# A change to a kernel

A Trainium2 kernel in Tile. Each change is traced through the code before it is run; then its result is given, and at the end why.

## The inputs

From the reference program:

~~~python
D_MODEL = 1024
BATCH = 1
SEQ = 1024
DEPTH = 1
MEM_LEN = 256
N_HEADS_MLA = 8
QK_NOPE_DIM = 64
QK_ROPE_DIM = 32
QK_HEAD_DIM = QK_NOPE_DIM + QK_ROPE_DIM
V_HEAD_DIM = 64
Q_LORA_RANK = 3 * D_MODEL // 8
KV_LORA_RANK = D_MODEL // 4
MLA_WIDTH = N_HEADS_MLA * V_HEAD_DIM
CONV_WIDTH = D_MODEL // 2
CONV_K = 3
N_HEADS_MEM = 4
MEM_HEAD_DIM = 128
MEM_WIDTH = N_HEADS_MEM * MEM_HEAD_DIM
N_BRANCH = 3
ROPE_BASE = 10000.0
Q_BLOCK = 128
EPS = 1e-6
IN_SIZES = (Q_LORA_RANK, KV_LORA_RANK, QK_ROPE_DIM,
            CONV_WIDTH, CONV_WIDTH, CONV_WIDTH,
            MEM_WIDTH,
            MLA_WIDTH, CONV_WIDTH, MEM_WIDTH,
            N_BRANCH * D_MODEL)
IN_WIDTH = sum(IN_SIZES)
kernel_name = 'hybrid_mla_shortconv_memxattn_encoder'
_drawn_inputs = setup_inputs
def setup_inputs(seed: int = 0) -> dict:
    key = jax.random.key(seed)
    ks = jax.random.split(key, 24)
    def nrm(k, shape, scale):
        return jax.random.normal(k, shape, jnp.float32) * scale
    def gain(k, shape):
        return 1.0 + 0.1 * jax.random.normal(k, shape, jnp.float32)
    x = nrm(ks[0], (BATCH, SEQ, D_MODEL), 1.0)
    mem = nrm(ks[1], (BATCH, MEM_LEN, D_MODEL), 1.0)
    offset = jax.random.randint(ks[2], (BATCH, 1), 0, 1024, dtype=jnp.int32)
    positions = jnp.arange(SEQ, dtype=jnp.int32)[None, :] + offset
    return {
        'x': x,
        'mem': mem,
        'positions': positions,
        'norm_g': gain(ks[3], (DEPTH, D_MODEL)),
        'w_in': nrm(ks[4], (DEPTH, D_MODEL, IN_WIDTH), D_MODEL ** -0.5),
        'b_gate': nrm(ks[5], (DEPTH, N_BRANCH * D_MODEL), 0.1),
        'q_norm_g': gain(ks[6], (DEPTH, Q_LORA_RANK)),
        'w_uq': nrm(ks[7], (DEPTH, Q_LORA_RANK, N_HEADS_MLA * QK_HEAD_DIM), Q_LORA_RANK ** -0.5),
        'kv_norm_g': gain(ks[8], (DEPTH, KV_LORA_RANK)),
        'w_ukv': nrm(ks[9], (DEPTH, KV_LORA_RANK, N_HEADS_MLA * (QK_NOPE_DIM + V_HEAD_DIM)), KV_LORA_RANK ** -0.5),
        'q_head_g': gain(ks[10], (DEPTH, QK_HEAD_DIM)),
        'k_head_g': gain(ks[11], (DEPTH, QK_HEAD_DIM)),
        'conv_w': nrm(ks[12], (DEPTH, CONV_K, CONV_WIDTH), CONV_K ** -0.5),
        'conv_b': nrm(ks[13], (DEPTH, CONV_WIDTH), 0.1),
        'mem_norm_g': gain(ks[14], (DEPTH, D_MODEL)),
        'w_mkv': nrm(ks[15], (DEPTH, D_MODEL, 2 * MEM_WIDTH), D_MODEL ** -0.5),
        'mem_q_g': gain(ks[16], (DEPTH, MEM_HEAD_DIM)),
        'mem_k_g': gain(ks[17], (DEPTH, MEM_HEAD_DIM)),
        'w_br_attn': nrm(ks[18], (DEPTH, MLA_WIDTH, D_MODEL), MLA_WIDTH ** -0.5),
        'w_br_conv': nrm(ks[19], (DEPTH, CONV_WIDTH, D_MODEL), CONV_WIDTH ** -0.5),
        'w_br_mem': nrm(ks[20], (DEPTH, MEM_WIDTH, D_MODEL), MEM_WIDTH ** -0.5),
        'w_out': nrm(ks[21], (DEPTH, D_MODEL, D_MODEL), D_MODEL ** -0.5),
    }
def setup_inputs(seed=0):
    import zlib
    import numpy as np
    out = dict(_drawn_inputs(seed))
    spreads = {}
    factors = {'b_gate': 4.716,
     'q_norm_g': 8.0,
     'kv_norm_g': 8.0,
     'q_head_g': 8.0,
     'k_head_g': 8.0,
     'mem_norm_g': 8.0,
     'mem_q_g': 8.0,
     'mem_k_g': 8.0,
     'conv_b': 6.672}
    for name, (base, spread) in spreads.items():
        noise = np.random.default_rng([zlib.crc32(name.encode()), seed]).standard_normal(out[name].shape)
        drawn = base * np.exp(spread * noise) if base else spread * noise
        out[name] = __import__('jax').numpy.asarray(drawn.astype(out[name].dtype))
    for name, factor in factors.items():
        out[name] = (out[name] * factor).astype(out[name].dtype)
    return out
~~~

## The kernel

This version passes the check below. Parts that the changes do not touch are left out, as marked.

~~~python
from contextlib import ExitStack
import numpy as np
import concourse.bass as bass
import concourse.tile as tile
from concourse import mybir
from concourse.masks import make_identity
F32 = mybir.dt.float32
F32R = mybir.dt.float32r
I32 = mybir.dt.int32
AF = mybir.ActivationFunctionType
ALU = mybir.AluOpType
AX = mybir.AxisListType
PSUM = bass.MemoryType.PSUM
P = 128
S = 1024
D = 1024
TB = S // P
KT = D // P
M = 256
H = 8
DN, DR, DH, DV = 64, 32, 96, 64
QL, KL = 384, 256
HM, DM = 4, 128
EPS = 1e-6
MAGIC = 12582912.0
NB = 256
# ... lines 27 to 38 left out
class K:
# ... lines 40 to 43 left out
    def split(self, raw, hi, lo, eng="P", eng_lo=None):
        nc = self.nc
        eng_lo = eng_lo or eng
        if eng == "P":
            nc.gpsimd.tensor_scalar(out=hi, in0=raw, scalar1=1.0, scalar2=1.0, op0=ALU.mult, op1=ALU.mult)
        elif eng == "A":
            nc.scalar.copy(hi, raw)
        else:
            nc.vector.tensor_copy(hi, raw)
        e = nc.gpsimd if eng_lo == "P" else nc.vector
        e.tensor_tensor(out=lo, in0=raw, in1=hi.bitcast(F32), op=ALU.subtract)
    def evac(self, ps, hi, lo, scale=None):
        nc = self.nc
        if scale is None:
            nc.scalar.copy(hi, ps)
            nc.vector.tensor_tensor(out=lo, in0=ps, in1=hi.bitcast(F32), op=ALU.subtract)
        else:
            nc.scalar.activation(out=hi, in_=ps, func=AF.Copy, scale=scale)
            nc.vector.scalar_tensor_tensor(out=lo, in0=ps, scalar=scale, in1=hi.bitcast(F32), op0=ALU.mult, op1=ALU.subtract)
# ... lines 63 to 67 left out
    def mm3(self, out, lh, ll, rh, rl, f, e):
        mm = self.nc.tensor.matmul
        mm(out, lh, rh, start=f, stop=False)
        mm(out, lh, rl, start=False, stop=False)
        mm(out, ll, rh, start=False, stop=e)
    def pool(self, st, name, bufs=1, side="left", **k):
        return st.enter_context(self.tc.tile_pool(name=name, bufs=bufs, side=side, reuse_waits="tile", **k))
    def psum(self, st, name):
        return st.enter_context(self.tc.tile_pool(name=name, bufs=1, space=PSUM, reuse_waits="tile"))
    def run(self):
        tc, nc, a = self.tc, self.nc, self.a
        with ExitStack() as st:
            const = self.pool(st, "const")
            dram = st.enter_context(tc.tile_pool(name="dram", bufs=1, space=bass.MemoryType.DRAM))
            self.const = const
            self.ident = const.tile([P, P], F32, name="ident")
# ... lines 84 to 93 stand in the diff
                d[n] = dram.tile([P, 4, S], F32, name="d_" + n)
            for n in ("oc", "om", "oa"):
                for x in "hl":
                    d[n + x] = dram.tile([P, 4, S], F32, name="d_%s%s" % (n, x))
# ... lines 98 to 128 stand in the diff
        v.tensor_scalar_mul(t, ang, 4097.0)
        v.tensor_tensor(out=hi, in0=t, in1=ang, op=ALU.subtract)
        v.tensor_tensor(out=hi, in0=t, in1=hi, op=ALU.subtract)
        v.tensor_tensor(out=lo, in0=ang, in1=hi, op=ALU.subtract)
        flat = lambda x: x.rearrange("p a t c -> p (a t c)")
        h_, n_, f_ = flat(hl), flat(n2), flat(f2)
        for i, part in enumerate(reversed(_turn_parts())):
            v.tensor_scalar(out=n_, in0=h_, scalar1=part, scalar2=MAGIC, op0=ALU.mult, op1=ALU.add)
# ... lines 137 to 154 left out
        for i in range(2):
# ... lines 156 to 159 left out
            v.tensor_tensor(out=self.tabs[:, i, 1, :, 0, :], in0=t, in1=g2, op=ALU.mult)
            v.tensor_tensor(out=self.tabs[:, i, 1, :, 1, :], in0=sn, in1=g1, op=ALU.mult)
    def phase1(self, sr):
        tc, nc, a, d = self.tc, self.nc, self.a, self.d
        v, gp = nc.vector, nc.gpsimd
        with ExitStack() as st:
            wp = self.pool(st, "wu")
            wk = self.pool(st, "wk0")
# ... lines 168 to 174 stand in the diff
            wl = wlp.tile([P, KT, 672], F32R, name="wl")
            wkh = wp.tile([P, 2, 1024], F32R, name="wkh")
            wkl = wp.tile([P, 2, 1024], F32R, name="wkl")
            wqh = wp.tile([P, 3, 768], F32R, name="wuqh")
            wql = wp.tile([P, 3, 768], F32R, name="wuql")
            ones = wp.tile([1, P], F32, name="ones")
            gp.memset(ones, 1.0)
            X, HN, LT, KN, QN = {}, {}, {}, {}, {}
            def load_x(tb):
# ... lines 184 to 190 stand in the diff
                nc.scalar.copy(dst, t[:, :n])
            def stA(tb):
                ts = slice(tb * P, (tb + 1) * P)
                x = X.pop(tb)
                st1 = wk.tile([P, 2], F32, name="st1", bufs=3)
                xs = wk.tile([P, D], F32, name="xs")
                nc.scalar.activation(out=xs, in_=x, func=AF.Square, accum_out=st1[:, 0:1])
                self.rstd(st1[:, 1:2], st1[:, 0:1], D)
                if tb == 0:
                    v.tensor_scalar_mul(xs, x, st1[:, 1:2])
                else:
                    v.scalar_tensor_tensor(out=xs, in0=x, scalar=st1[:, 1:2], in1=gb, op0=ALU.mult, op1=ALU.mult)
                for g in range(2):
                    tr = ps.tile([P, 4, P], F32, name="tr", bufs=3)
                    for j in range(4):
                        kt = 4 * g + j
                        nc.tensor.transpose(tr[:, j, :], xs[:, kt * P:(kt + 1) * P], self.ident)
# ... lines 208 to 214 stand in the diff
                ts = slice(tb * P, (tb + 1) * P)
                pq = ps.tile([P, QL], F32, name="pq")
                pk = ps.tile([P, KL + DR], F32, name="pk")
                for kt in range(KT):
                    h_, l_ = self.hh[:, kt, ts], self.hl[:, kt, ts]
                    f, e = kt == 0, kt == KT - 1
# ... lines 221 to 231 stand in the diff
                self.rstd(s[:, 2:4], s[:, 0:2], 1.0)
                v.scalar_tensor_tensor(out=ls[:, :QL], in0=pq, scalar=s[:, 2:3], in1=gl[:, :QL], op0=ALU.mult, op1=ALU.mult)
                v.scalar_tensor_tensor(out=ls[:, QL:], in0=pk[:, :KL], scalar=s[:, 3:4], in1=gl[:, QL:], op0=ALU.mult, op1=ALU.mult)
                HN[tb] = (ls, kro, s[:, 4:5])
            def stC(tb):
                ls = HN[tb][0]
                hi = wk.tile([P, 5, P], F32R, name="lath")
                lo = wk.tile([P, 5, P], F32R, name="latl")
                for c0, n in ((0, 3), (3, 2)):
                    tr = ps.tile([P, 4, P], F32, name="tr", bufs=3)
                    for j in range(n):
                        nc.tensor.transpose(tr[:, j, :], ls[:, (c0 + j) * P:(c0 + j + 1) * P], self.ident)
                    self.evac(tr[:, :n, :], hi[:, c0:c0 + n, :], lo[:, c0:c0 + n, :])
                LT[tb] = (hi, lo)
# ... lines 246 to 254 left out
                pv = ps.tile([P, 4, 2, DV], F32, name="mm", bufs=3)
# ... lines 256 to 260 left out
                pk = ps.tile([P, H, DN], F32, name="mm", bufs=3)
                for k in range(2):
                    self.mm3(pk, hi[:, 3 + k, :], lo[:, 3 + k, :], wkh[:, k, :512], wkl[:, k, :512], k == 0, k == 1)
                kn = KN[tb] = wk.tile([P, H, DH], F32, name="kn")
# ... lines 265 to 273 left out
                qn = QN[tb] = wk.tile([P, H, DH], F32, name="qn")
# ... lines 275 to 277 left out
                    pq = ps.tile([P, 4, DH], F32, name="mm", bufs=3)
# ... lines 279 to 281 left out
                    sq = wk.tile([P, 4, DH], F32, name="qsq")
# ... lines 283 to 288 left out
                rb = wk.tile([P, H, DR], F32, name="rb")
# ... lines 290 to 295 left out
            def stE(tb):
                ts = slice(tb * P, (tb + 1) * P)
                for src, dst, i in ((KN.pop(tb), d["k"], 1), (QN.pop(tb), d["q"], 0)):
                    for g in range(2):
                        tr = ps.tile([P, 4, P], F32, name="tr", bufs=3)
                        for j in range(4):
                            nc.tensor.transpose(tr[:DH, j, :], src[:, 4 * g + j, :], self.ident)
                        t = wk.tile([DH, 4, 2, P], F32R, name="qkt", bufs=2)
                        self.evac(tr[:DH], t[:, :, 0, :], t[:, :, 1, :], self.hg[:, i:i + 1])
                        for x in range(2):
                            nc.sync.dma_start(dst[4 * g:4 * g + 4, :, x, ts].rearrange("h d s -> d h s"), t[:, :, x, :].bitcast(F32))
            def load_w(src, hi, lo, n, e1="P", e2="P", q=None):
                raw = wk.tile([P, D], F32, name="raw", bufs=4)
# ... lines 309 to 364 stand in the diff
    def dense(self, items):
        nc = self.nc
        wp = self.wp
# ... lines 368 to 381 stand in the diff
        split(0)
# ... lines 383 to 393 stand in the diff
            for hf in range(2):
                c = slice(hf * 512, hf * 512 + 512)
                o = self.ps.tile([P, 512], F32, name="mm", bufs=3)
                for k in range(KT):
                    w1, w2 = wh[:, k * P:(k + 1) * P], wl[:, k * P:(k + 1) * P]
                    mm(o, w1, self.hh[:, k, c], start=k == 0, stop=False)
                    yield
                    mm(o, w1, self.hl[:, k, c], start=False, stop=False)
                    yield
                    mm(o, w2, self.hh[:, k, c], start=False, stop=k == KT - 1)
                    if k == KT - 1:
                        fin(hf, c, o)
                    yield
        return body
    def pull(self, n=10 ** 9):
        for _ in range(n):
            try:
                next(self.gen)
            except StopIteration:
                return
            self.pulled += 1
    def pull_to(self, n):
        self.pull(n - self.pulled)
    def conv_items(self, wk):
        nc, a, d, v = self.nc, self.a, self.d, self.nc.vector
        items = []
        for c in range(4):
# ... lines 421 to 438 left out
            def f_g(hf, cs, o, T=T, c=c):
                t = T["t"]
                if hf == 0:
                    T["sg"] = wk.tile([P, S], F32, name="csg", bufs=1)
                sg = T["sg"]
                nc.scalar.activation(out=sg[:, cs], in_=o, func=AF.Sigmoid)
                v.tensor_tensor(out=sg[:, cs], in0=o, in1=sg[:, cs], op=ALU.mult)
                v.tensor_tensor(out=t[:, cs], in0=t[:, cs], in1=sg[:, cs], op=ALU.mult)
                if hf == 1:
                    oh = wk.tile([P, S], F32R, name="coh", bufs=1)
                    ol = wk.tile([P, S], F32R, name="col", bufs=1)
                    self.split(t, oh, ol, "A", "V")
# ... lines 451 to 457 stand in the diff
        items = []
        for c in range(4):
# ... lines 460 to 472 stand in the diff
        items = []
        for f in range(8):
            for b in range(3):
# ... lines 476 to 486 stand in the diff
        v = nc.vector
        with ExitStack() as sm:
            mp = self.pool(sm, "mp", side="right")
            mt = M // P
            self.mk = [mp.tile([P, HM, M], F32R, name="mk" + x) for x in "hl"]
            self.mv = [mp.tile([P, mt, HM * DM], F32R, name="mv" + x) for x in "hl"]
            with ExitStack() as s2:
                self.ps = self.psum(s2, "ps1")
                with ExitStack() as s3:
                    wk = self.pool(s3, "wk1", side="right")
                    conv = self.conv_items(wk)
                    mkv = self.mkv_items(wk)
# ... lines 499 to 504 stand in the diff
                    self.pull_to(192)
                    self.mem_norm(wk)
                    self.pull_to(816)
                    self.mem_kv_a(wk)
                    self.pull_to(864)
                    self.mem_kv_b(wk)
                    self.pull_to(950)
                    wq = self.pool(sm, "wqm")
                    wq_t = [wq.tile([P, KT, 512], F32R, name="wq" + x) for x in "hl"]
# ... lines 514 to 527 stand in the diff
        nc.sync.dma_start(gb, a["mem_norm_g"].partition_broadcast(P))
        for t_ in range(M // P):
            ts = slice(t_ * P, (t_ + 1) * P)
            x = wk.tile([P, D], F32, name="mx")
            nc.sync.dma_start(x, a["mem"][ts, :])
            xs = wk.tile([P, D], F32, name="mxs")
            s1 = wk.tile([P, 2], F32, name="ms1", bufs=2)
# ... lines 535 to 538 left out
            for g in range(2):
                tr = self.ps.tile([P, 4, P], F32, name="tr1", bufs=1)
# ... lines 541 to 545 left out
    def mkv_items(self, wk):
# ... lines 547 to 550 left out
        items = []
        for kt in range(KT):
            def body(wh, wl, kt=kt):
                f, e = kt == 0, kt == KT - 1
                for t_ in range(M // P):
                    ts = slice(t_ * P, (t_ + 1) * P)
                    for lhs, w, s_, e_ in ((self.mh, wh, f, False), (self.mh, wl, False, False), (self.ml, wh, False, e)):
# ... lines 558 to 564 stand in the diff
        for t_ in range(M // P):
            self.evac(self.pm[t_][:, 1, :], self.mv[0][:, t_, :], self.mv[1][:, t_, :])
            kn = wk.tile([P, HM, DM], F32, name="mkn", bufs=2)
            self.head_norm(wk, kn, self.pm[t_][:, 0, :].rearrange("p (h d) -> p h d", d=DM), HM, DM)
            self.mkn.append(kn)
    def mem_kv_b(self, wk):
        nc = self.nc
        for t_ in range(M // P):
            ts = slice(t_ * P, (t_ + 1) * P)
            tr = self.ps.tile([P, 4, P], F32, name="tr1", bufs=1)
# ... lines 575 to 586 left out
    def mem_attn(self, st, wq):
        tc, nc, a, d = self.tc, self.nc, self.a, self.d
        v, ps = nc.vector, self.ps
        mt = M // P
        sc = DM ** -0.5
        wk = self.pool(st, "wk3", bufs=2, side="right")
        QN, QT, PR, PT = {}, {}, {}, {}
        def q(tb):
            ts = slice(tb * P, (tb + 1) * P)
            pq = ps.tile([P, 512], F32, name="mm", bufs=3)
            for kt in range(KT):
                self.mm3(pq, self.hh[:, kt, ts], self.hl[:, kt, ts], wq[0][:, kt, :], wq[1][:, kt, :], kt == 0, kt == KT - 1)
            QN[tb] = wk.tile([P, HM, DM], F32, name="qn")
            self.head_norm(wk, QN[tb], pq.rearrange("p (h d) -> p h d", d=DM), HM, DM)
        def qt(tb):
            tr = ps.tile([P, 4, P], F32, name="tr", bufs=2)
# ... lines 603 to 627 left out
                tr = ps.tile([P, 2, mt, P], F32, name="tr", bufs=2)
# ... lines 629 to 632 left out
        def o(blk):
            bs = slice(blk * NB, (blk + 1) * NB)
            pts = PT.pop(blk)
            for g in range(2):
# ... lines 637 to 639 left out
                ob = wk.tile([P, 2, NB], F32, name="om", bufs=1)
                po = ps.tile([P, 2, NB], F32, name="po")
                for hh in range(2):
                    h = 2 * g + hh
                    for k in range(mt):
                        vh, vl = (x[:, k, h * DM:(h + 1) * DM] for x in self.mv)
                        self.mm3(po[:, hh, :], vh, vl, pts[g][0][:, hh, k, :], pts[g][1][:, hh, k, :], k == 0, k == mt - 1)
                v.tensor_tensor(out=ob, in0=po, in1=gm, op=ALU.mult)
                oh = wk.tile([P, 2, NB], F32R, name="omh", bufs=1)
                ol = wk.tile([P, 2, NB], F32R, name="oml", bufs=1)
                self.split(ob, oh, ol)
                nc.sync.dma_start(d["omh"][:, gs, bs], oh.bitcast(F32))
                nc.sync.dma_start(d["oml"][:, gs, bs], ol.bitcast(F32))
# ... lines 653 to 659 stand in the diff
            if i and i % 2 == 0:
                o(i // 2 - 1)
            qt(i)
            self.pull(10)
            sm(i)
        self.pull(30)
        t(TB - 1)
        self.pull(15)
        o(TB // 2 - 1)
    def mla(self, st, sh):
        tc, nc, a, d = self.tc, self.nc, self.a, self.d
        v, ps = nc.vector, self.ps
# ... lines 672 to 675 left out
        wk = self.pool(st, "wk5", bufs=2, side="right")
        HD, PR, PT = {}, {}, {}
        cur = {}
        def load(h):
            if h >= H:
                return
            q = kp.tile([DH, 2, S], F32R, name="q")
            k = kp.tile([DH, 2, S], F32R, name="k")
            vv = kp.tile([P, TB, 2 * DV], F32R, name="v")
            nc.sync.dma_start(q.bitcast(F32), d["q"][h])
            nc.sync.dma_start(k.bitcast(F32), d["k"][h])
            nc.sync.dma_start(vv.bitcast(F32), d["v"][:, :, h, :])
            HD[h] = (q, k, vv)
# ... lines 689 to 711 left out
                tr = ps.tile([P, 4, P], F32, name="tr", bufs=2)
# ... lines 713 to 717 left out
        def pv(u):
            h, blk = divmod(u, NBLK)
            bs = slice(blk * NB, (blk + 1) * NB)
            vv = HD[h][2]
            pth, ptl = PT.pop(u)
            po = ps.tile([P, NB], F32, name="po")
            for kb in range(TB):
                nc.tensor.matmul(po, vv[:, kb, :], pth[:, kb, :], start=kb == 0, stop=False)
                nc.tensor.matmul(po, vv[:, kb, :], ptl[:, kb, :], start=False, stop=kb == TB - 1)
# ... lines 727 to 735 stand in the diff
            v.tensor_tensor(out=o[a0:a0 + 64, bs], in0=po[a0:a0 + 64, :], in1=tmp[a0:a0 + 64, :], op=ALU.add)
            if od == 1:
# ... lines 738 to 748 stand in the diff
        sm(0)
        for i in range(N):
            if i % TB == TB - 4 and i // TB >= 1:
# ... lines 752 to 876 stand in the diff
    import concourse.bacc as bacc
    from concourse.bass_utils import run_bass_kernel_spmd
    nc = bacc.Bacc("TRN2", target_bir_lowering=False, num_devices=1)
    arrays, aps = {}, {}
    for name, arr in layout(inputs).items():
        assert arr.shape == _SHAPES[name]
        arrays["in_" + name] = arr
# ... lines 884 to 890 left out
~~~

## The check

Each version is built for the chip and then run in the instruction-level simulator with its race detector on. The run must end, and the outputs must be finite and agree with the reference within bounds. A version can fail by a data race, a semaphore race, a deadlock, NaN or inf, wrong values, a read of memory that it has not written, or a refusal by the build. The simulator fills memory that was never written with NaN and refuses most reads of bytes that still belong to an earlier tile. Tile gives a tile its slot at its first write; tiles of one tag take their slots in the order in which the code first writes them, while other ready work may be reordered; a deadlock over slots is found when the kernel is built.

## Change 1, to the kernel above

~~~diff
--- before.py
+++ after.py
@@ -84,10 +84,10 @@
             make_identity(nc, self.ident)
             self.nhalf = const.tile([P, 8], F32, name="nhalf")
             nc.gpsimd.memset(self.nhalf, -0.5)
-            self.hg = const.tile([DH, 2], F32, name="hg")
-            self.bg = const.tile([P, 24], F32, name="bg")
-            self.cw = const.tile([P, 4, 4], F32, name="cw")
-            self.mg = const.tile([P, 2], F32, name="mg")
+            sm = self.small = const.tile([P, 132], F32, name="small")
+            self.gc, self.bg = sm[:, 0:8], sm[:, 8:32]
+            self.cw = sm[:, 32:48].rearrange("p (c k) -> p c k", k=4)
+            self.mg, self.hg = sm[:, 48:50], sm[:DH, 50:52]
             d = self.d = {}
             d["r"] = dram.tile([8, P, 3, S], F32, name="d_r")
             for n in ("ga", "gm"):
@@ -98,31 +98,28 @@
             for n in "qk":
                 d[n] = dram.tile([H, DH, 2, S], F32, name="d_" + n)
             d["v"] = dram.tile([P, TB, H, 2 * DV], F32, name="d_v")
-            with ExitStack() as sh:
+            self.st = st
+            self.s_o = st.enter_context(ExitStack())
+            with ExitStack() as s2:
+                sh = st.enter_context(ExitStack())
                 hp = self.pool(sh, "hT")
                 self.hh = hp.tile([P, KT, S], F32R, name="hh")
                 self.hl = hp.tile([P, KT, S], F32R, name="hl")
-                with ExitStack() as s2:
-                    self.phase1(s2)
-                    self.phase2(s2, sh)
+                self.phase1(st)
+                self.phase2(s2, sh)
             self.phase3(st)
-    def rope_tables(self, pool):
+    def rope_tables(self, pool, big):
         nc, a, v = self.nc, self.a, self.nc.vector
         sh = [P, TB, 16]
         self.tabs = pool.tile([P, 2, 2, TB, 2, 16], F32, name="tabs")
         pos = pool.tile([P, TB], I32, name="pos")
-        nc.scalar.dma_start(pos, a["positions"])
-        inv = pool.tile([P, 16], F32, name="inv")
-        nc.scalar.dma_start(inv, a["inv_freq"].partition_broadcast(P))
-        gr = pool.tile([P, 2, DR], F32, name="gr")
-        nc.scalar.dma_start(gr[:, 0, :], a["q_head_g"][DN:].partition_broadcast(P))
-        nc.scalar.dma_start(gr[:, 1, :], a["k_head_g"][DN:].partition_broadcast(P))
+        nc.sync.dma_start(pos, a["positions"])
+        inv = self.small[:, 52:68]
+        gr = self.small[:, 68:132].rearrange("p (i d) -> p i d", d=DR)
         posf = pool.tile([P, TB], F32, name="posf")
         v.tensor_copy(posf, pos)
         ang, t = (pool.tile(sh, F32, name="r%d" % i) for i in range(2))
-        hl = pool.tile([P, 2, TB, 16], F32, name="rhl")
-        n2 = pool.tile([P, 2, TB, 16], F32, name="rn")
-        f2 = pool.tile([P, 2, TB, 16], F32, name="rf")
+        hl, n2, f2 = (big[:, i * 256:(i + 1) * 256].rearrange("p (a t c) -> p a t c", a=2, c=16) for i in range(3))
         hi, lo = hl[:, 0], hl[:, 1]
         f, n = f2[:, 0], n2[:, 0]
         v.tensor_tensor(out=ang, in0=posf.unsqueeze(2).broadcast_to(sh), in1=inv.unsqueeze(1).broadcast_to(sh), op=ALU.mult)
@@ -168,7 +165,6 @@
             sl = st.enter_context(ExitStack())
             wlp = self.pool(sl, "wlat", side="right")
             ps = self.psum(st, "ps0")
-            gc = wp.tile([P, KT], F32, name="gc")
             gb = wp.tile([P, D], F32, name="gb")
             gl = wp.tile([P, QL + KL], F32, name="gl")
             wh = wlp.tile([P, KT, 672], F32R, name="wh")
@@ -184,7 +180,7 @@
                 X[tb] = wk.tile([P, D], F32, name="raw", bufs=4)
                 for hf in range(2):
                     c = slice(hf * 512, hf * 512 + 512)
-                    (nc.sync if hf else nc.scalar).dma_start(X[tb][:, c], a["x"][tb * P:(tb + 1) * P, c])
+                    nc.sync.dma_start(X[tb][:, c], a["x"][tb * P:(tb + 1) * P, c])
             def bcast(dst, row, n):
                 t = ps.tile([P, 512], F32, name="mm", bufs=3)
                 nc.tensor.matmul(t[:, :n], ones, row, start=True, stop=True)
@@ -208,7 +204,7 @@
                     if tb == 0:
                         for j in range(4):
                             kt = 4 * g + j
-                            self.evac(tr[:, j, :], self.hh[:, kt, ts], self.hl[:, kt, ts], gc[:, kt:kt + 1])
+                            self.evac(tr[:, j, :], self.hh[:, kt, ts], self.hl[:, kt, ts], self.gc[:, kt:kt + 1])
                     else:
                         self.evac(tr, self.hh[:, 4 * g:4 * g + 4, ts], self.hl[:, 4 * g:4 * g + 4, ts])
             def stB(tb):
@@ -221,11 +217,11 @@
                     for lhs, w, s_, e_ in ((h_, wh, f, False), (h_, wl, False, False), (l_, wh, False, e)):
                         nc.tensor.matmul(pq, lhs, w[:, kt, :QL], start=s_, stop=e_)
                         nc.tensor.matmul(pk, lhs, w[:, kt, QL:], start=s_, stop=e_)
-                kro = wk.tile([P, 4, DR], F32, name="kro", bufs=2)
+                kro = wk.tile([P, 4, DR], F32, name="kro", bufs=3)
                 kp = kro[:, 0, :]
                 nc.scalar.copy(kp, pk[:, KL:])
                 s = wk.tile([P, 5], F32, name="st2", bufs=3)
-                ls = wk.tile([P, QL + KL], F32, name="ls")
+                ls = wk.tile([P, QL + KL], F32, name="ls", bufs=2)
                 nc.scalar.activation(out=ls[:, :QL], in_=pq, func=AF.Square, scale=QL ** -0.5, accum_out=s[:, 0:1])
                 nc.scalar.activation(out=ls[:, QL:], in_=pk[:, :KL], func=AF.Square, scale=KL ** -0.5, accum_out=s[:, 1:2])
                 nc.scalar.activation(out=kro[:, 1, :], in_=kp, func=AF.Square, accum_out=s[:, 4:5])
@@ -309,56 +305,55 @@
                 (q or nc.sync).dma_start(raw[:, :n], src)
                 self.split(raw[:, :n], hi, lo, e1, e2)
             load_x(0)
-            nc.scalar.dma_start(gc, a["norm_gc"])
-            rows = [wk.tile([P, D], F32, name="raw", bufs=4) for _ in range(2)]
-            nc.scalar.dma_start(rows[0][0:1, :], a["norm_g"].unsqueeze(0))
-            nc.scalar.dma_start(rows[1][0:1, :QL], a["q_norm_g"].unsqueeze(0))
-            nc.scalar.dma_start(rows[1][0:1, QL:QL + KL], a["kv_norm_g"].unsqueeze(0))
+            nc.sync.dma_start(self.small, a["small"])
             stA(0)
-            self.rope_tables(wp)
+            split = ["AV", "PP", "AV", "AV", "PP", "AV", "AV", "AP"]
             for kt in range(KT):
-                load_w(a["w_lat"][:, kt, :], wh[:, kt, :], wl[:, kt, :], 672, "A", "V" if kt % 2 else "P")
-                if kt == 0:
-                    for c in range(2):
-                        bcast(gb[:, c * 512:c * 512 + 512], rows[0][0:1, c * 512:c * 512 + 512], 512)
-                    bcast(gl[:, :QL], rows[1][0:1, :QL], QL)
-                    bcast(gl[:, QL:], rows[1][0:1, QL:QL + KL], KL)
+                load_w(a["w_lat"][:, kt, :], wh[:, kt, :], wl[:, kt, :], 672, *split[kt])
                 if kt == 3:
                     load_x(1)
+            rows = [wk.tile([P, H, DH], F32, name=n).rearrange("p h d -> p (h d)") for n in ("kn", "qn")]
+            for c in range(2):
+                nc.sync.dma_start(rows[c][0:1, :512], a["norm_g"].unsqueeze(0)[:, c * 512:c * 512 + 512])
+                bcast(gb[:, c * 512:c * 512 + 512], rows[c][0:1, :512], 512)
+            stB(0)
+            stA(1)
+            rows = [wk.tile([P, H, DH], F32, name=n).rearrange("p h d -> p (h d)") for n in ("kn", "qn")]
+            nc.sync.dma_start(rows[0][0:1, :640], a["lat_g"].unsqueeze(0))
+            bcast(gl[:, :QL], rows[0][0:1, :QL], QL)
+            bcast(gl[:, QL:], rows[0][0:1, QL:QL + KL], KL)
             load_x(2)
-            nc.gpsimd.memset(self.hg[DN:, :], 1.0)
-            nc.sync.dma_start(self.hg[:DN, 0:1], a["q_head_g"][:DN].unsqueeze(1))
-            nc.sync.dma_start(self.hg[:DN, 1:2], a["k_head_g"][:DN].unsqueeze(1))
+            self.rope_tables(wp, wk.tile([P, H, DH], F32, name="qn").rearrange("p h d -> p (h d)"))
             for k in range(2):
                 load_w(a["w_ukv"][:, k, :], wkh[:, k, :], wkl[:, k, :], 1024, "A", "P")
             for k in range(3):
                 load_w(a["w_uq"][:, k, :], wqh[:, k, :], wql[:, k, :], 768, "A", "P")
-            for t in range(TB):
-                if t + 3 < TB:
-                    load_x(t + 3)
-                if 0 <= t - 1:
-                    stC(t - 1)
+            for t in range(1, TB):
+                if t + 2 < TB:
+                    load_x(t + 2)
+                if t == 1:
+                    stC(0)
                 if t + 1 < TB:
                     stA(t + 1)
                 stB(t)
-                if 0 <= t - 1:
-                    stD(t - 1)
-                if 0 <= t - 2:
-                    stE(t - 2)
-            nc.sync.dma_start(self.bg, a["b_gate"])
-            nc.sync.dma_start(self.cw, a["conv_wb"])
-            nc.sync.dma_start(self.mg[:, 0:1], a["mem_q_g"].unsqueeze(1))
-            nc.sync.dma_start(self.mg[:, 1:2], a["mem_k_g"].unsqueeze(1))
+                if t >= 2:
+                    stD(t - 2)
+                    stC(t - 1)
+                if t >= 3:
+                    stE(t - 3)
             sl.close()
             self.wp = self.pool(sr, "wst", side="right")
             self.ps = ps
             self.items = self.gate_items("gm", 20)
+            self.items[0]["eng"] = self.items[1]["eng"] = "AV"
             self.gen = self.dense(self.items)
             self.pulled = 0
+            stD(TB - 2)
             stC(TB - 1)
-            stE(TB - 2)
+            stE(TB - 3)
             self.pull(12)
             stD(TB - 1)
+            stE(TB - 2)
             self.pull(36)
             stE(TB - 1)
             self.pull(24)
@@ -368,14 +363,14 @@
         raws, ws = {}, {}
         def load(i):
             if i < len(items):
-                raws[i] = wp.tile([P, 1024], F32, name="wraw", bufs=3)
-                nc.sync.dma_start(raws[i], items[i][0])
+                raws[i] = wp.tile([P, 1024], F32, name="wraw", bufs=2)
+                nc.sync.dma_start(raws[i], items[i]["src"])
         def split(i):
             if i < len(items):
-                dst = items[i][2] if len(items[i]) > 2 else None
+                dst = items[i].get("dst")
                 if dst is None:
                     dst = (wp.tile([P, 1024], F32R, name="whi", bufs=2), wp.tile([P, 1024], F32R, name="wlo", bufs=2))
-                self.split(raws.pop(i), dst[0], dst[1])
+                self.split(raws.pop(i), dst[0], dst[1], *items[i].get("eng", "P"))
                 ws[i] = dst
         load(0)
         load(1)
@@ -383,11 +378,11 @@
         i = -1
         while i + 1 < len(items):
             i += 1
+            split(i + 1)
             load(i + 2)
-            split(i + 1)
             wh, wl = ws.pop(i)
-            if items[i][1] is not None:
-                yield from items[i][1](wh, wl)
+            if "body" in items[i]:
+                yield from items[i]["body"](wh, wl)
     def feat(self, fin):
         def body(wh, wl):
             mm = self.nc.tensor.matmul
@@ -451,7 +446,7 @@
                     nc.sync.dma_start(d["och"][:, c], oh.bitcast(F32))
                     nc.sync.dma_start(d["ocl"][:, c], ol.bitcast(F32))
             for base, fin in ((4, f_c), (8, f_u), (0, f_b), (16, f_g)):
-                items.append((a["w_feat"][base + c], self.feat(fin)))
+                items.append(dict(src=a["w_feat"][base + c], body=self.feat(fin)))
         return items
     def gate_items(self, name, base):
         nc, a, d, v = self.nc, self.a, self.d, self.nc.vector
@@ -460,13 +455,13 @@
             T = {}
             def fin(hf, cs, o, T=T, c=c):
                 if hf == 0:
-                    T["sg"] = self.wp.tile([P, S], F32, name="sg", bufs=2)
+                    T["sg"] = self.wp.tile([P, S], F32, name="sg", bufs=3)
                 sg = T["sg"]
                 nc.scalar.activation(out=sg[:, cs], in_=o, func=AF.Sigmoid)
                 v.tensor_tensor(out=sg[:, cs], in0=o, in1=sg[:, cs], op=ALU.mult)
                 if hf == 1:
                     nc.sync.dma_start(d[name][:, c, :], sg)
-            items.append((a["w_feat"][base + c], self.feat(fin)))
+            items.append(dict(src=a["w_feat"][base + c], body=self.feat(fin)))
         return items
     def r_items(self):
         nc, a, d = self.nc, self.a, self.d
@@ -476,11 +471,11 @@
                 T = {}
                 def fin(hf, cs, o, T=T, f=f, b=b):
                     if hf == 0:
-                        T["sg"] = self.wp.tile([P, S], F32, name="sg", bufs=2)
+                        T["sg"] = self.wp.tile([P, S], F32, name="sg", bufs=3)
                     nc.scalar.activation(out=T["sg"][:, cs], in_=o, func=AF.Identity, bias=self.bg[:, b * 8 + f:b * 8 + f + 1])
                     if hf == 1:
                         nc.sync.dma_start(d["r"][f, :, b, :], T["sg"])
-                items.append((a["w_feat"][24 + b * 8 + f], self.feat(fin)))
+                items.append(dict(src=a["w_feat"][24 + b * 8 + f], body=self.feat(fin)))
         return items
     def phase2(self, st, sh):
         tc, nc, a, d = self.tc, self.nc, self.a, self.d
@@ -499,6 +494,8 @@
                     items = self.items
                     items += conv[:3]
                     for i, it in enumerate(conv[3:]):
+                        if 0 < i <= 8:
+                            it["eng"] = "AV"
                         items.append(it)
                         if i < 8:
                             items.append(mkv[i])
@@ -514,14 +511,58 @@
                     for i, it in enumerate(self.gate_items("ga", 12)):
                         items.append(it)
                         dst = [t[:, 2 * i:2 * i + 2, :].rearrange("p a b -> p (a b)") for t in wq_t]
-                        items.append((a["w_qmem"][:, 2 * i:2 * i + 2, :].rearrange("p a b -> p (a b)"), None, dst))
+                        items.append(dict(src=a["w_qmem"][:, 2 * i:2 * i + 2, :].rearrange("p a b -> p (a b)"), dst=dst))
                     items += self.r_items()
+                    items += self.br_items()
                     self.pull_to(1248)
             self.ps = self.psum(st, "ps2")
             self.mem_attn(sm, wq_t)
         with ExitStack() as sm:
             self.mla(sm, sh)
-        self.pull()
+    def br_items(self):
+        nc, a, d, v = self.nc, self.a, self.d, self.nc.vector
+        order = [(g, b, n) for g in range(4) for b, n in ((1, "oc"), (2, "om"), (0, "oa"))]
+        todo = [(2 * g + x, b) for g, b, _ in order for x in range(2)]
+        sigs, acc = {}, {}
+        def ahead(n):
+            while n > len(sigs) and todo:
+                f, b = todo.pop(0)
+                t = self.wp.tile([P, S], F32, name="sg", bufs=3)
+                nc.sync.dma_start(t, d["r"][f, :, b, :])
+                nc.scalar.activation(out=t, in_=t, func=AF.Sigmoid)
+                sigs[f, b] = t
+        items = []
+        for g, b, n in order:
+            def body(wh, wl, g=g, b=b, n=n):
+                mm = nc.tensor.matmul
+                rh, rl = self.o[n]
+                for x in range(2):
+                    f = 2 * g + x
+                    ahead(2)
+                    sig = sigs.pop((f, b))
+                    if b == 1:
+                        acc[f] = self.accp.tile([P, S], F32, name="acc", bufs=2)
+                    for hf in range(2):
+                        c = slice(hf * 512, hf * 512 + 512)
+                        o = self.ps.tile([P, 512], F32, name="mm", bufs=3)
+                        for k in range(4):
+                            w1, w2 = (w[:, x * 512 + k * P:x * 512 + (k + 1) * P] for w in (wh, wl))
+                            mm(o, w1, rh[:, k, c], start=k == 0, stop=False)
+                            yield
+                            mm(o, w1, rl[:, k, c], start=False, stop=False)
+                            yield
+                            mm(o, w2, rh[:, k, c], start=False, stop=k == 3)
+                            if k == 3:
+                                if b == 1:
+                                    v.tensor_tensor(out=acc[f][:, c], in0=o, in1=sig[:, c], op=ALU.mult)
+                                else:
+                                    v.tensor_tensor(out=sig[:, c], in0=o, in1=sig[:, c], op=ALU.mult)
+                                    v.tensor_tensor(out=acc[f][:, c], in0=acc[f][:, c], in1=sig[:, c], op=ALU.add)
+                                if b == 0:
+                                    self.split(acc[f][:, c], self.yh[:, f, c], self.yl[:, f, c], "A", "V")
+                            yield
+            items.append(dict(src=a["w_br"][g, b], body=body))
+        return items
     def mem_norm(self, wk):
         nc, a, v = self.nc, self.a, self.nc.vector
         gb = wk.tile([P, D], F32, name="mgb")
@@ -558,7 +599,7 @@
                         for hf in range(2):
                             nc.tensor.matmul(self.pm[t_][:, hf, :], lhs[:, kt, ts], w[:, hf * 512:hf * 512 + 512], start=s_, stop=e_)
                             yield
-            items.append((a["w_mkv"][:, kt, :], body))
+            items.append(dict(src=a["w_mkv"][:, kt, :], body=body))
         return items
     def mem_kv_a(self, wk):
         self.mkn = []
@@ -653,7 +694,7 @@
                 self.pull(6)
         for i in range(TB):
             q(i)
-            self.pull(6)
+            self.pull(6 if i else 20)
             if i:
                 t(i - 1)
                 self.pull(10)
@@ -727,9 +768,7 @@
             pr, od = divmod(h, 2)
             if od == 0 and blk == 0:
                 cur["o"] = wk.tile([P, S], F32, name="o", bufs=1)
-                cur["ga"] = wk.tile([P, S], F32, name="ga", bufs=1)
-                nc.sync.dma_start(cur["ga"], d["ga"][:, pr, :])
-            o, ga = cur["o"], cur["ga"]
+            o = cur["o"]
             a0, b0 = (0, 64) if od == 0 else (64, 0)
             tmp = wk.tile([P, NB], F32, name="otmp")
             nc.scalar.copy(tmp[a0:a0 + 64, :], po[b0:b0 + 64, :])
@@ -738,11 +777,15 @@
                 gp = nc.gpsimd
                 oh = wk.tile([P, NB], F32R, name="oah")
                 ol = wk.tile([P, NB], F32R, name="oal")
-                gp.tensor_tensor(out=o[:, bs], in0=o[:, bs], in1=ga[:, bs], op=ALU.mult)
+                ga = wk.tile([P, NB], F32, name="ga")
+                nc.sync.dma_start(ga, d["ga"][:, pr, bs])
+                gp.tensor_tensor(out=o[:, bs], in0=o[:, bs], in1=ga, op=ALU.mult)
                 self.split(o[:, bs], oh, ol)
                 nc.sync.dma_start(d["oah"][:, pr, bs], oh.bitcast(F32))
                 nc.sync.dma_start(d["oal"][:, pr, bs], ol.bitcast(F32))
         N = H * TB
+        r_end = 1248 + 24 * 48
+        IR, IB = 50, 55
         load(0)
         self.pull(36)
         load(1)
@@ -752,125 +795,96 @@
                 load(i // TB + 1)
             if i + 1 < N:
                 sm(i + 1)
-            self.pull(15)
+            if i <= IR:
+                self.pull_to(r_end - (r_end - self.pulled) * (IR - i) // (IR + 1 - i))
+            elif i >= IB:
+                self.pull_to(r_end + 48 - (r_end + 48 - self.pulled) * (N - 1 - i) // (N - i))
             if i % nj == 0 and i:
                 pv(i // nj - 1)
             t(i)
+            if i == IR:
+                sh.close()
+                self.open_out()
+        self.pull(12)
         pv(N // nj - 1)
-    def feat3(self, out, wh, wl, rh, rl, nk):
-        mm = self.nc.tensor.matmul
-        for k in range(nk):
-            f, e = k == 0, k == nk - 1
-            w1, w2 = wh[:, k * P:(k + 1) * P], wl[:, k * P:(k + 1) * P]
-            for w, r, s_, e_ in ((w1, rh, f, False), (w1, rl, False, False), (w2, rh, False, e)):
-                for hf in range(2):
-                    c = slice(hf * 512, hf * 512 + 512)
-                    mm(out[:, c], w, r[:, k, c], start=s_, stop=e_)
+    def open_out(self):
+        nc, d = self.nc, self.d
+        self.accp = self.pool(self.st, "acc")
+        opl = self.pool(self.s_o, "ol")
+        self.o = {}
+        for n in ("oc", "om"):
+            self.o[n] = [opl.tile([P, 4, S], F32R, name=n + x) for x in "hl"]
+            for k in range(4):
+                for t, x in zip(self.o[n], "hl"):
+                    nc.sync.dma_start(t[:, k, :].bitcast(F32), d[n + x][:, k, :])
     def phase3(self, st):
         tc, nc, a, d = self.tc, self.nc, self.a, self.d
         v = nc.vector
-        o = {}
+        wp = self.wp
         with ExitStack() as s2:
-            opl = self.pool(s2, "ol")
-            for n in ("oc", "om"):
-                o[n] = [opl.tile([P, 4, S], F32R, name=n + x) for x in "hl"]
-            for n in ("oc", "om"):
-                for k in range(4):
-                    for t, x in zip(o[n], "hl"):
-                        nc.sync.dma_start(t[:, k, :].bitcast(F32), d[n + x][:, k, :])
-            wp = self.pool(st, "wst6", side="right")
             yp = self.pool(st, "y", side="right")
-            yh = yp.tile([P, 8, S], F32R, name="yh")
-            yl = yp.tile([P, 8, S], F32R, name="yl")
             oap = self.pool(s2, "oa", side="right")
-            o["oa"] = [oap.tile([P, 4, S], F32R, name="oa" + x) for x in "hl"]
+            self.yh = yp.tile([P, 8, S], F32R, name="yh")
+            self.yl = yp.tile([P, 8, S], F32R, name="yl")
+            self.o["oa"] = [oap.tile([P, 4, S], F32R, name="oa" + x) for x in "hl"]
             for k in range(4):
-                for t, x in zip(o["oa"], "hl"):
+                for t, x in zip(self.o["oa"], "hl"):
                     nc.sync.dma_start(t[:, k, :].bitcast(F32), d["oa" + x][:, k, :])
-            ps = self.psum(st, "ps6")
-            br = [(1, "oc"), (2, "om"), (0, "oa")]
-            items = [(f0 + g, b, n) for f0 in range(0, 8, 2) for b, n in br for g in range(2)]
-            W = {}
-            def load(i):
-                if i >= len(items):
-                    return
-                f, b, n = items[i]
-                raw = wp.tile([P, 512], F32, name="braw", bufs=2)
-                nc.sync.dma_start(raw, a["w_br"][f, :, b * 512:(b + 1) * 512])
-                hi = wp.tile([P, 512], F32R, name="bhi", bufs=2)
-                lo = wp.tile([P, 512], F32R, name="blo", bufs=2)
-                self.split(raw, hi, lo)
-                sig = wp.tile([P, S], F32, name="sig", bufs=3)
-                nc.sync.dma_start(sig, d["r"][f, :, b, :])
-                nc.scalar.activation(out=sig, in_=sig, func=AF.Sigmoid)
-                W[i] = (hi, lo, sig)
-            load(0)
-            acc = {}
-            for i, (f, b, n) in enumerate(items):
-                load(i + 1)
-                wh, wl, sig = W.pop(i)
-                pb = ps.tile([P, S], F32, name="mm", bufs=4)
-                self.feat3(pb, wh, wl, o[n][0], o[n][1], 4)
-                if f not in acc:
-                    acc[f] = wp.tile([P, S], F32, name="acc", bufs=2)
-                    v.tensor_tensor(out=acc[f], in0=pb, in1=sig, op=ALU.mult)
-                else:
-                    v.tensor_tensor(out=sig, in0=pb, in1=sig, op=ALU.mult)
-                    v.tensor_tensor(out=acc[f], in0=acc[f], in1=sig, op=ALU.add)
-                if b == 0:
-                    self.split(acc[f], yh[:, f, :], yl[:, f, :], "A", "V")
+            ps = self.ps = self.psum(st, "ps6")
+            self.pull()
+        self.s_o.close()
         wo_p = self.pool(st, "wo")
         wo = []
         for f in range(8):
-            raw = wp.tile([P, S], F32, name="sig", bufs=3)
+            raw = wp.tile([P, S], F32, name="wraw", bufs=2)
             nc.sync.dma_start(raw, a["w_out"][:, f, :])
             hi = wo_p.tile([P, D], F32R, name="wo%dh" % f)
             lo = wo_p.tile([P, D], F32R, name="wo%dl" % f)
-            if f % 2:
-                self.split(raw, hi, lo, "A", "V")
-            else:
-                self.split(raw, hi, lo)
+            self.split(raw, hi, lo, *("AV" if f % 2 else "PP"))
             wo.append((hi, lo))
         for tb in range(TB):
             ts = slice(tb * P, (tb + 1) * P)
-            x = wp.tile([P, D], F32, name="acc", bufs=2)
+            x = self.accp.tile([P, D], F32, name="acc", bufs=2)
             nc.sync.dma_start(x, a["x"][ts, :])
-            po = ps.tile([P, D], F32, name="mm", bufs=4)
-            for f in range(8):
-                wh, wl = wo[f]
-                for lhs, w, s_, e_ in ((yh, wh, f == 0, False), (yh, wl, False, False), (yl, wh, False, f == 7)):
-                    for hf in range(2):
-                        c = slice(hf * 512, hf * 512 + 512)
-                        nc.tensor.matmul(po[:, c], lhs[:, f, ts], w[:, c], start=s_, stop=e_)
-            v.tensor_tensor(out=x, in0=po, in1=x, op=ALU.add)
-            nc.sync.dma_start(a["out"][ts, :], x)
+            for hf in range(2):
+                c = slice(hf * 512, hf * 512 + 512)
+                po = ps.tile([P, 512], F32, name="mm", bufs=3)
+                for f in range(8):
+                    self.mm3(po, self.yh[:, f, ts], self.yl[:, f, ts], wo[f][0][:, c], wo[f][1][:, c], f == 0, f == 7)
+                v.tensor_tensor(out=x[:, c], in0=po, in1=x[:, c], op=ALU.add)
+                nc.sync.dma_start(a["out"][ts, c], x[:, c])
 _SHAPES = {
-    "x": (S, D), "mem": (M, D), "positions": (P, TB), "inv_freq": (16,), "norm_g": (D,), "norm_gc": (P, KT),
-    "w_lat": (P, KT, 672), "q_norm_g": (QL,), "kv_norm_g": (KL,), "w_feat": (48, P, 1024),
-    "b_gate": (P, 24), "conv_wb": (P, 4, 4), "q_head_g": (DH,), "k_head_g": (DH,),
-    "mem_q_g": (DM,), "mem_k_g": (DM,), "mem_norm_g": (D,), "w_mkv": (P, KT, 1024),
+    "x": (S, D), "mem": (M, D), "positions": (P, TB), "small": (P, 132), "norm_g": (D,),
+    "w_lat": (P, KT, 672), "lat_g": (QL + KL,), "w_feat": (48, P, 1024),
+    "mem_norm_g": (D,), "w_mkv": (P, KT, 1024),
     "w_qmem": (P, KT, 512), "w_ukv": (P, 2, 1024), "w_uq": (P, 3, 768),
-    "w_br": (8, P, 1536), "w_out": (P, 8, 1024),
+    "w_br": (4, 3, P, 1024), "w_out": (P, 8, 1024),
 }
 def layout(i):
     i = {k: np.asarray(v)[0] for k, v in i.items()}
     w = i["w_in"].reshape(KT, P, -1)
     rows = lambda m: np.ascontiguousarray(m.transpose(1, 0, 2))
-    o = {k: i[k] for k in ("x", "mem", "norm_g", "q_norm_g", "kv_norm_g", "q_head_g", "k_head_g", "mem_q_g", "mem_k_g", "mem_norm_g")}
-    o["norm_gc"] = i["norm_g"].reshape(KT, P).T
+    o = {k: i[k] for k in ("x", "mem", "norm_g", "mem_norm_g")}
+    o["lat_g"] = np.concatenate([i["q_norm_g"], i["kv_norm_g"]])
     o["positions"] = i["positions"].reshape(TB, P).T
-    o["inv_freq"] = np.float32(10000.0) ** (-np.arange(0, DR, 2, dtype=np.float32) / np.float32(DR))
+    inv = np.float32(10000.0) ** (-np.arange(0, DR, 2, dtype=np.float32) / np.float32(DR))
+    head = np.ones((P, 2), np.float32)
+    head[:DN, 0], head[:DN, 1] = i["q_head_g"][:DN], i["k_head_g"][:DN]
+    row = lambda v: np.broadcast_to(v, (P, v.size))
+    o["small"] = np.concatenate([
+        i["norm_g"].reshape(KT, P).T, i["b_gate"].reshape(24, P).T,
+        np.concatenate([i["conv_w"], i["conv_b"][None]], 0).reshape(4, 4, P).transpose(2, 1, 0).reshape(P, 16),
+        i["mem_q_g"][:, None], i["mem_k_g"][:, None], head,
+        row(inv), row(i["q_head_g"][DN:]), row(i["k_head_g"][DN:])], axis=1)
     o["w_lat"] = rows(w[:, :, :672])
     o["w_qmem"] = rows(w[:, :, 2208:2720])
     wf = np.concatenate([w[:, :, 672:2208], w[:, :, 2720:]], axis=2)
     o["w_feat"] = wf.reshape(KT, P, 48, P).transpose(2, 1, 0, 3).reshape(48, P, 1024)
-    o["b_gate"] = i["b_gate"].reshape(24, P).T
-    o["conv_wb"] = np.concatenate([i["conv_w"], i["conv_b"][None]], 0).reshape(4, 4, P).transpose(2, 1, 0)
     o["w_mkv"] = rows(i["w_mkv"].reshape(KT, P, HM, 2, DM).transpose(0, 1, 3, 2, 4).reshape(KT, P, 1024))
     o["w_ukv"] = rows(i["w_ukv"].reshape(2, P, H, 2, 64).transpose(0, 1, 3, 2, 4).reshape(2, P, 1024))
     o["w_uq"] = rows(i["w_uq"].reshape(3, P, 768))
-    br = np.stack([i["w_br_attn"], i["w_br_conv"], i["w_br_mem"]]).reshape(3, 4, P, 8, P)
-    o["w_br"] = br.transpose(3, 2, 0, 1, 4).reshape(8, P, 1536)
+    br = np.stack([i["w_br_attn"], i["w_br_conv"], i["w_br_mem"]]).reshape(3, 4, P, 4, 2, P)
+    o["w_br"] = br.transpose(3, 0, 2, 4, 1, 5).reshape(4, 3, P, 1024)
     o["w_out"] = rows(i["w_out"].reshape(8, P, D))
     return {k: np.ascontiguousarray(o[k]) for k in _SHAPES}
 def kernel(**inputs):
~~~

### Trace

1. Hunks in order.
 - Constants: `hg`, `bg`, `cw`, `mg`, `gc` become slices of one `small` tile [P,132].
 - `run`: stack `s_o` is new, `sh` sits in `st`, `phase1(st)` puts `wst` on the outer stack.
 - `rope_tables`: `inv`, `gr` come from `small`; `hl`, `n2`, `f2` are slices of a "qn" tile.
 - phase1: loads go to sync; `kro` bufs 3, `ls` bufs 2; rows for `gb` and `gl` go through "kn"/"qn"; `stB(0)` and `stA(1)` move before the loop; stages C/D/E run later.
 - `dense`: dict items, `wraw` bufs 2, split before load; `sg` bufs 3.
 - phase2: `br_items` are appended.
 - mla: `ga` per block, pulls steered by `r_end`, `sh.close()` and `open_out()` at `i == IR`.
 - phase3: branch work moves into the generator, `wo` after `s_o.close()`, half-width output.
 - `_SHAPES`/`layout`: `small`, `lat_g`, new `w_br` order.

2. `small` widths. The concatenation gives 8 + 24 + 16 + 1 + 1 + 2 + 16 + 32 + 32 = 132. Slices 0:8, 8:32, 32:48, 48:50, 50:52, 52:68 and 68:132 match in order. The old memset of `hg[DN:]` to 1.0 is covered by `head = np.ones`. The DMA `nc.sync.dma_start(self.small, a["small"])` precedes `stA(0)`, which reads `self.gc`. Closed.

3. Phase 1 prologue, by hand.
 - `load_x(0)`, the small DMA, `stA(0)`. For tb == 0 it scales by `st1` only and takes the gain in `evac`, so `gb` is not needed.
 - Eight `load_w` calls fill `wh`, `wl`; `*split[kt]` unpacks "AV", "PP" or "AP" into two engine names.
 - For c = 0, 1 the rows "kn" and "qn" receive half of `norm_g`, and `bcast` writes `gb[:, 0:512]` and `gb[:, 512:1024]`.
 - Then `stB(0)`, then `stA(1)`.
 - Only after these come `nc.sync.dma_start(rows[0][0:1, :640], a["lat_g"].unsqueeze(0))` and `bcast(gl[:, :QL], ...)`, `bcast(gl[:, QL:], ...)`.

4. Question: what does `stB(0)` read? Its body ends with `v.scalar_tensor_tensor(out=ls[:, :QL], in0=pq, scalar=s[:, 2:3], in1=gl[:, :QL], ...)` and the same with `gl[:, QL:]`. `stB` is a plain function, so these are issued at the call. `gl` is created by `gl = wp.tile([P, QL + KL], F32, name="gl")` and its only writers are the two `bcast` calls, now after the call.
 In the old order both bcasts stood in the `kt == 0` branch, ahead of every `stB`. The old pair was deleted and nothing replaces it before `stB(0)`. Dependencies follow program order: the read of `gl` has no earlier writer, and the later bcast becomes a write after that read, so reordering cannot rescue it. This is a read of 640 columns per partition that no instruction has written.

5. Could another path write `gl` first? The removed `rows[1]` DMAs for `q_norm_g` and `kv_norm_g` are gone, and the names are gone from `_SHAPES`. The stB lines between the matmuls and `self.rstd` are printed and write only `kro`, `s`, `ls`. `rope_tables` runs later and does not receive `gl`. No writer precedes; the suspicion stands.

6. Stage lifetimes in the loop. At t=3 the order is `stA(4)`, `stB(3)`, `stD(1)`, `stC(2)`, `stE(0)`. `kro` tiles 1, 2, 3 are live: three slots. `ls` 2 and 3 are live: two slots. "kn" of `stD(1)` needs `stE(0)`'s reads, which need `tr` tiles behind those of `stC(2)`; `stC(2)` needs "lath" back from `stD(1)`, whose printed reads of `hi`, `lo` are matmuls into the three "mm" slots, independent of the "kn" write. No cycle shows in the printed lines; part of `stD` is left out. After the loop D(6), C(7), E(5), D(7), E(6), E(7) complete the set.

7. The second `rows` list creates a "qn" tile that is never written, so it takes no slot. The rope "qn" has 768 columns and uses 3 × 256. This does no harm.

8. Generator counts. gm 192 + conv 768 + mkv 96 + ga 192 = 1248; the r items are 24 × 48, so `r_end` = 2400. At i = 50 `pull_to(r_end)` ends the last reader of `hh`, then `sh.close()`. Branch items yield 2·2·4·3 = 48; item 0 ends at i = 63, and `self.pull(12)` ends exactly one "mm" group of item 1, so no open accumulation crosses from `ps2` to `ps6`. `yh` is first needed by item 2, after phase3 creates it. Where `kp` is placed is left out, so whether `hT` is topmost on its side cannot be shown.

9. `ahead(2)`: `todo` starts (0,1), (1,1), (0,2), (1,2), the order in which bodies pop. At most two tiles wait and one is in use: three "sg" slots. "acc" holds f and f+1 in two.

10. `w_br`: reshape axes are (b, k, p, g, x, m), transposed to (g, b, p, x, k, m), matching `x * 512 + k * P`. Correct.

11. Phase 3 space in bytes: `ol` 65536, `oa` 32768, `y` 65536, `wst` 36864, `acc` 8192, const 512 + 32 + 544 (528 padded) = 1088; sum 209984, against about 208 KiB = 212992 by the Trainium skill's SBUF page. It fits.

12. Weighing. The unwritten `gl` read is certain on every schedule and is met in the first token block. The simulator fills unwritten memory with NaN and refuses bytes of an earlier tile; the first symptom is expected to be the read itself. A builder complaint about a tile without a slot, or NaN seen downstream, are the lesser alternatives. The unseen `kp` placement ranks behind. The forecast is a read of memory never written.

Verdict before the run: it reads memory that it has not written, or goes out of bounds (chance of passing: 3 in 100).

### Result

The version read memory that it had not written, or went out of bounds.

~~~text
RuntimeError: Attempt to read data for sbuf tensor gl_98 (id: 12) accessed memory that's uninitialized
~~~

## Trying a fix

Step 4 of the trace found this fault. The tensor `gl_98` (id: 12) in the message is the `gl` tile, which the early `stB(0)` reads as a gain before either `bcast` has filled it. The call has to follow both.

~~~diff
--- before.py
+++ after.py
@@ -317,5 +317,4 @@
                 nc.sync.dma_start(rows[c][0:1, :512], a["norm_g"].unsqueeze(0)[:, c * 512:c * 512 + 512])
                 bcast(gb[:, c * 512:c * 512 + 512], rows[c][0:1, :512], 512)
-            stB(0)
             stA(1)
             rows = [wk.tile([P, H, DH], F32, name=n).rearrange("p h d -> p (h d)") for n in ("kn", "qn")]
@@ -323,4 +322,5 @@
             bcast(gl[:, :QL], rows[0][0:1, :QL], QL)
             bcast(gl[:, QL:], rows[0][0:1, QL:QL + KL], KL)
+            stB(0)
             load_x(2)
             self.rope_tables(wp, wk.tile([P, H, DH], F32, name="qn").rearrange("p h d -> p (h d)"))
~~~

Both `bcast` calls now cover columns 0:384 and 384:640 of `gl` before `stB(0)` reads them. `stA(1)` needs only `gb` and `X[1]`, both supplied earlier, and writes other columns of `hh` and `hl` than `stB(0)` reads. `stC(0)` still follows. No tile or byte is added. The remaining risk is a later fault that the early stop hid, such as in the left-out `stD` lines or phase 3. Chance of passing: 88 in 100.

The patched version passed the check.

The run confirms that the early read of `gl` was the fault and that nothing behind it fails the check; no chip ran the patched version. The patch cures it. It gives up the order `stB(0)` before `stA(1)`: in program order the matmuls of `stB(0)` now stand behind the transposes of `stA(1)`, though Tile may reorder ready work. Moving the second `rows` block, with its DMA and both `gl` broadcasts, ahead of `stB(0)` would keep it; that was not run. The forecast's "needs only `gb` and `X[1]`" is false: the transposes also read `self.ident`.

## Why change 1 failed

The rule comes from the code: a tile needs a writer before its first reader in program order. Before the change, both broadcasts stood in the `kt == 0` branch of the weight loop, ahead of every `stB`, and that placement alone protected the read.

A chip would be harmed too (not run): `stB(0)` would scale the latents of tokens 0 to 127 by whatever bytes lay in that slot, and those latents go on to form queries, keys and values.

The trace in hindsight. The forecast was right, by the real cause. Steps 4 and 5 decided it and hold: the first set the call order, the second excluded any other writer.

Steps 6 and 8 leaned on left-out lines, `stD` and the place of `kp`, and said so. Both doubts concern code that the patched version keeps, so its pass settles them for this check: no slot deadlock and no refusal over the pools. Step 12 listed a builder complaint and downstream NaN as alternatives; the message rules both out as the first failure.

To carry over. When a change hoists a stage call out of a loop into the prologue, list every tile the stage reads and confirm that each tile's writer stands before the new call, above all where the same change also moves that tile's load or broadcast.
